# A change to a kernel

A Trainium2 kernel in raw Bass. Each change is traced through the code before it is run; then its result is given, and at the end why.

## The inputs

From the reference program:

~~~python
D_MODEL = 1024
BATCH = 1
SEQ = 256
DEPTH = 2
F32 = jnp.float32
PLE_DIM = 256
EPS = 1e-6
NEG = -1e30
TINY = 1e-30
SSD_W = D_MODEL
SSD_HEAD_DIM = 64
SSD_H = SSD_W // SSD_HEAD_DIM
SSD_G = 2
SSD_HG = SSD_H // SSD_G
SSD_N = 128
SSD_CONV = 5
SSD_XBC = SSD_W + 2 * SSD_G * SSD_N
SSD_CHUNK = 64
HG_W = D_MODEL
HG_HEAD_DIM = 128
HG_H = HG_W // HG_HEAD_DIM
HG_CHUNK = 16
ML_W = D_MODEL
ML_HEAD_DIM = 128
ML_H = ML_W // ML_HEAD_DIM
ML_CHUNK = 64
N_BRANCH = 3
D_FF = 2816
FFN_CONV = 3
IN_SIZES = (SSD_W, SSD_XBC, 2 * SSD_H,
            HG_W, 2 * HG_W, HG_W, HG_W,
            ML_W, ML_W, ML_W, 2 * ML_H, 2 * ML_H, ML_W,
            N_BRANCH * D_MODEL)
N_IN = sum(IN_SIZES)
DEPTH_2 = 1
MIX_WIDTH = D_MODEL
ATTN_WIDTH = MIX_WIDTH // 2
POOL_WIDTH = MIX_WIDTH - ATTN_WIDTH
N_DIFF_HEADS = 4
DIFF_HEAD_DIM = ATTN_WIDTH // (2 * N_DIFF_HEADS)
DIFF_VALUE_DIM = 2 * DIFF_HEAD_DIM
ROT_DIM = DIFF_HEAD_DIM // 4
ROPE_THETA = 500000.0
Q_BLOCK = 128
TOP_K_IN_GROUP = 2
def setup_inputs(seed=0):
    out = dict(first_inputs(seed))
    for name, value in second_inputs(seed + 1).items():
        if name != "x":
            out[name + "_2"] = value
    return out
def setup_inputs(seed=0):
    import zlib
    import numpy as np
    out = dict(_drawn_inputs(seed))
    spreads = {}
    factors = {'ssd_d': 6.849,
     'ssd_norm_g': 3.826,
     'hg_lb_raw': 5.278,
     'hg_norm_g': 6.539,
     'ml_i_bias': 8.0,
     'ml_norm_g': 7.413,
     'norm_ffn_g': 2.998,
     'ffn_conv_b': 3.005,
     'norm1_g_2': 8.0,
     'lambda_q1_2': 8.0,
     'lambda_k1_2': 8.0,
     'lambda_q2_2': 3.501,
     'lambda_k2_2': 8.0,
     'subln_g_2': 8.0,
     'pool_scale_2': 4.29,
     'norm2_g_2': 6.824,
     'b_router_group_2': 8.0,
     'b_router_expert_2': 8.0,
     'final_g_2': 2.957}
    for name, (base, spread) in spreads.items():
        noise = np.random.default_rng([zlib.crc32(name.encode()), seed]).standard_normal(out[name].shape)
        drawn = base * np.exp(spread * noise) if base else spread * noise
        out[name] = jnp.asarray(drawn.astype(out[name].dtype))
    for name, factor in factors.items():
        out[name] = (out[name] * factor).astype(out[name].dtype)
    return out
~~~

## The kernel

This version passes the check below. Parts that the changes do not touch are left out, as marked.

~~~python
from contextlib import ExitStack
import numpy as np
import concourse.bass as bass
from concourse import mybir
F32 = mybir.dt.float32
U32 = mybir.dt.uint32
F32R = mybir.dt.float32r
I32 = mybir.dt.int32
ONE_BITS = 0x3F800000
ALU = mybir.AluOpType
ACT = mybir.ActivationFunctionType
AX_X = mybir.AxisListType.X
# ... lines 13 to 15 left out
KC = D // P
# ... lines 17 to 20 left out
TINY = 1e-30
SSD_H, HG_H, ML_H = 16, 8, 8
SSD_CONV, FFN_CONV = 5, 3
FF = 2816
HG_DELAY = 2
FC = FF // P
UC = 2 * P
UNIT = KC * UC
RING = 4
ERING = 12
E_ONCE = 9
E_TWICE = 6
E_PLACES = E_ONCE + ERING + 1
E_EARLY = 7
GBANKS = 3
KINDS = (["rows"] + ["z"] * 4 + ["xbc"] * 6 + ["hf"] * 8 + ["hq"] * 4 + ["hi"] * 4 + ["hg"] * 4
         + ["mq"] * 4 + ["mk"] * 4 + ["mv"] * 4 + ["mo"] * 4
         + ["gs", "bs"] * 4 + ["gh"] * 4 + ["gm"] * 4 + ["bh"] * 4 + ["bm"] * 4
         + ["out"] * 4 + ["up"] * 22 + ["down"] * 12 + ["ple"] + ["pleg"] * 4)
OF = {k: KINDS.index(k) for k in dict.fromkeys(KINDS)}
PAIRS1 = 3
ADA1 = len(KINDS)
KINDS = KINDS + ["ada"] * (2 * PAIRS1)
UNITS = len(KINDS)
def unit_order():
    out, bh, o = [], OF["bh"], OF["out"]
    ple = OF["ple"]
# ... lines 48 to 55 stand in the diff
            out += [ADA1 + 4, ADA1 + 5]
        elif n == o + 3:
            out.append(ple)
    return out
ORDER = unit_order()
POS = {n: at for at, n in enumerate(ORDER)}
def bank_uses():
    use, out = 0, {}
    for n in ORDER:
        kind = KINDS[n]
        if kind == "ple":
            out[n] = None
        elif kind == "down":
            out[n] = use
# ... lines 70 to 77 stand in the diff
            use += 1
    return out, use
USE, USES = bank_uses()
EARLY = [n for n, kind in enumerate(KINDS) if kind in ("z", "xbc", "hf", "hq", "hi", "hg")]
MID = [n for n, kind in enumerate(KINDS) if kind in ("gh", "gm", "bh", "bm", "out")][2:]
SCAN = [n for n, kind in enumerate(KINDS) if kind in ("mo", "gs")] + [OF["gh"], OF["gh"] + 1]
FIRST_SCAN = [n for n, kind in enumerate(KINDS) if kind in ('mq', 'mk', 'mv')]
SPLIT = EARLY + FIRST_SCAN + SCAN + MID + [n for n, kind in enumerate(KINDS) if kind in ("up", "down", "pleg")]
SPLITS = len(SPLIT)
NTH_SPLIT = {n: i for i, n in enumerate(SPLIT)}
assert UNITS % RING == 0 and USES % GBANKS == 0
USES_PER_BANK = USES // GBANKS
PAR = {}
_at = 0
for _name, _n in (("mix_g", 8), ("conv_w", 60), ("conv_b", 12), ("ssd_d", 8), ("ssd_g", 8), ("hg_g", 8),
                  ("ml_g", 8), ("ffn_g", 8), ("fconv_w", 132), ("fconv_b", 44), ("row_b", 1), ("a_log", 1),
                  ("lb_raw", 32), ("lb_mask", 2), ("p", 512)):
    PAR[_name] = _at
    _at += _n
NPAR = _at
CON = {}
_at = 0
for _name, _n in (("ident", 128), ("ones", 128), ("fw", 512), ("quarters", 1), ("bw", 512), ("mf", 256), ("mb", 256),
                  ("small", 160), ("lev", 256)):
    CON[_name] = _at
    _at += _n
NCON = _at
# ... lines 105 to 139 left out
def constants2():
    c = np.zeros((P, NCON2), np.float32)
    rot_dim = HD2 // 4
    hf = rot_dim // 2
# ... lines 144 to 148 left out
    for base in (0, HD2):
        for i in range(hf):
            ct[base + i], ct[base + i + hf] = cos[:, i], cos[:, i]
            sn[base + i], sn[base + i + hf] = -sin[:, i], sin[:, i]
            rot[base + i + hf, base + i] = 1.0
            rot[base + i, base + i + hf] = 1.0
# ... lines 155 to 183 left out
    def __init__(self, sem, per_layer, credit=0):
        self.sem, self.per, self.credit = sem, per_layer, credit
    def at(self, lay, n):
        return lay * self.per + (self.credit + n)
class Steps:
    def __init__(self, eng, sem):
        self.eng, self.sem, self.n = eng, sem, 0
# ... lines 191 to 195 left out
def program(nc, stream, par_d, con_d, x_d, par2_d, con2_d, out, upto=None):
    ctx = ExitStack()
    with ctx:
# ... lines 199 to 205 left out
        as_r, at = {}, 0
# ... lines 207 to 245 left out
        def flat(at, n):
            return arena[:, at:at + n, :].rearrange("p c s -> p (c s)")
# ... lines 248 to 251 left out
        HF, HQ, HV, HG, HK, HVT = 42, 58, 66, 74, 82, 98
# ... lines 253 to 255 left out
        MQ, MK, MO, MERGED = 106, 114, 66, 122
        MVT, ME, MA, HSUM, GH, GM = 32, (51, 54), (82, 85), 98, 88, 8
        HID, FT, PLE, PLG = 8, (98, 100), 42, 50
        WHI, UHI, HHI, HIDHI = (58, 66, 74), 130, 82, 102
# ... lines 260 to 279 left out
        G = [bank(i) for i in range(GBANKS)]
        four = ctx.enter_context(nc.psum_tensor("banks_by_token", [P, 4, 512], F32))
        A = [four[:, q, :] for q in range(4)] + [bank(GBANKS + 4)]
# ... lines 283 to 346 left out
        def signal(name, per_layer, credit=0):
            return Signal(sem(name), per_layer, credit)
# ... lines 349 to 355 left out
        freed = [signal(f"bank{i}_read", USES_PER_BANK) for i in range(GBANKS)]
# ... lines 357 to 370 left out
        tok_ok = signal("rows_by_token_copied", 1)
        cum_ok = signal("cumulative_sums_ready", 3)
        m_ok = signal("m_rows_ready", 1)
        em_ok = signal("exp_minus_m_ready", 1)
        emT = signal("exp_minus_m_transposed", 1)
        rows_fin = signal("row_scalars_ready", 1)
        xs_ok = signal("xs_ready", 1)
        xT = signal("xs_transposed", 4)
        xT_cp = signal("xs_by_token_copied", 4)
        cb_ok = signal("cb_ready", 2)
        cb_cp = signal("cb_copied", 2)
        bc_in = [sem(f"decay_row_landed{i}") for i in range(4)]
        rows_out = sem("rows_stored")
        SPREADS = (SSD_H + ML_H) // 4
        e_landed += [one.sem for one in (lb_in, lb_exp, nega_exp, sp_abs, sp_ln, rows_ok)]
        E_BASE = [16] * 4 + [0] * (ERING // 2 - 4) + [DEPTH] * (ERING // 2)
        once_landed = [one.sem for one in (rowsT, tok_ok, m_ok, em_ok, emT, rows_fin)]
        once_landed += [xs_ok.sem]
        arg_ok = signal("decay_arguments_ready", SSD_H)
        exp_ok = signal("decays_ready", SSD_H)
        att_ok = signal("ssd_weights_ready", SSD_H)
        y_ok = signal("ssd_sums_ready", SSD_H // 2)
        y_cp = signal("ssd_sums_read", SSD_H // 2)
        yz_ok = signal("ssd_gated", 1)
        ysq = signal("ssd_squares_ready_then_added", 2)
        yss = signal("ssd_square_sums_ready", 1)
        yrs = signal("ssd_rstd_ready", 1)
# ... lines 398 to 404 stand in the diff
        hks = signal("hg_keys_side_by_side", 12)
        hqk = signal("hg_operands_ready", HSTEPS)
        hprod = signal("hg_products_ready", HSTEPS)
        hcp = signal("hg_weights_copied", HSTEPS)
        ho_ok = signal("hg_sums_ready", 4)
        ho_cp = signal("hg_sums_copied", 4)
        hsq = signal("hg_squares_ready", 1)
        hss = signal("hg_square_sums_ready", 1)
        hrs = signal("hg_rstd_ready", 4)
        yh_fin = signal("hg_branch_ready", 1)
        ones_ok = signal("ml_v_ones_set", 1)
        msig = signal("ml_output_gate_ready", 1)
        mqk = signal("ml_qk_ready", ML_H)
        marg = signal("ml_arguments_ready", ML_H)
        mexp = signal("ml_decays_ready", ML_H)
        matt = signal("ml_weights_ready", ML_H)
        mnum = signal("ml_sums_ready", ML_H)
        mh_cp = signal("ml_sums_read", ML_H)
        mcen = signal("ml_centred", 2)
        msq = signal("ml_squares_ready", 2)
        mvar = signal("ml_variance_ready", 2)
        mrs = signal("ml_rstd_ready", 2)
        mhn = signal("ml_normalised", 2)
        mhT = signal("ml_transposed", 4)
        ym_fin = signal("ml_branch_ready", 4)
        merge_ok = signal("merged_ready", 4)
        silu_ok = signal("ffn_silu_ready", 22)
# ... lines 432 to 520 left out
        def win_kept(j):
            b, before = use2(win_unit(j))
            return freed[b].sem, before + 1
        G2 = (UB2 + 5, UB2 + 5, UB2 + 6)
        def evac(lay, unit):
            k = USE[unit]
            s = freed[k % GBANKS]
            return s.sem, s.at(lay, k // GBANKS + 1)
        def last(kind):
            return OF[kind] + KINDS.count(kind) - 1
        sched = [("first_weights", 0), ("norm", 0), ("first_split", 1), ("parts", 0), ("split", 2), ("unit", 0), ("split", 3), ("lb", 0), ("rows", 0)]
        for n in range(1, OF["hf"]):
            sched += ([("split", n + 2)] if n > 1 else []) + [("unit", n)]
            if n == 1:
                sched.append(("silu_c", 0))
            if n == 2:
                sched.append(("keep_h", 0))
            if n in (3, 6, 9):
                sched.append((f"rows{n // 3}", 0))
        sched.append(("silu_x", 0))
        for i in range(22):
            k = i - 3
            if i < 20:
                sched.append(("hi", OF["hf"] + i + 2))
            if 0 <= k < SSD_H:
                sched.append(("bc", k))
            if 0 <= k - 1 < SSD_H:
# ... lines 548 to 564 stand in the diff
                sched.append(("hi", mq + i + 1))
            if i in (17, 19, 21):
                sched.append(("hi", gs + i - 15))
            elif i == 23:
                sched.append(("hi", gh))
            elif 11 <= i <= 15:
                sched.append(("hi", mo + i - 11 if i < 15 else gs))
            sched.append(("products", mq + i))
            k = i - HG_DELAY
# ... lines 574 to 586 stand in the diff
                sched.append(("hclamp_late", i - 3))
            if i == 16:
                sched.append(("msig", 0))
            if i + 1 < 12:
                sched.append(("lo", mq + i + 1))
            if i in (17, 19, 21):
                sched.append(("lo", gs + i - 15))
            elif i == 23:
                sched.append(("lo", gh))
            elif 11 <= i <= 15:
                sched.append(("lo", mo + i - 11 if i < 15 else gs))
            sched.append(("read", mq + i))
            if k - 1 == 8:
                sched.append(("ho", 0))
            if k - 1 == 17:
                sched.append(("ho", 1))
            if k - 2 == 17:
                sched.append(("hnorm", 0))
        sched += [("products", gh), ("split", gh + 1), ("products", gh + 1), ("mlA", 0), ("mlA", 1), ("split", gh + 2), ("read", gh),
                  ("hi", gh + 3), ("read", gh + 1)]
        bh, bm, out_, up = OF["bh"], OF["bm"], OF["out"], OF["up"]
        for i in range(1, 10):
            if i == 2:
                sched.append(("unit", gh + i))
            elif i == 7:
                sched += [("hi", MID[i]), ("unit", gh + i)]
            elif i >= 2:
                sched += [("split", MID[i]), ("unit", gh + i)] if i < 8 else [("products", bh + i - 8)]
            if i == 2:
                sched += [("ada", 1), ("ada_read", 1)]
# ... lines 617 to 620 left out
            if i == 9:
                sched += [("read", bh), ("split", bh + 2)]
# ... lines 623 to 626 left out
            if i == 1:
                sched.append(("lo", gh + 3))
# ... lines 629 to 634 left out
            elif i == 7:
                sched.append(("lo", MID[i]))
# ... lines 637 to 640 left out
        sched += [("hi", bh + 3), ("xhi", (2, range(2))), ("mlcentre", 1), ("mlprime", 0), ("products", bh + 2), ("read", bh + 1),
                  ("lo", bh + 3), ("mlvar", 1), ("mlscale", 1), ("xlo", (2, range(2))), ("products", bh + 3), ("read", bh + 2),
                  ("mlturn", 1), ("split", bm), ("ada", 2), ("xsplit", (2, range(2, 4))), ("ada_read", 2), ("read", bh + 3),
                  ("split", bm + 1)]
        sched += [("split", bm + 2), ("unit", bm), ("ada_cols", 2), ("split", bm + 3), ("unit", bm + 1), ("split", out_), ("unit", bm + 2),
                  ("xsplit", (3, range(3))), ("split", out_ + 1), ("unit", bm + 3), ("xsplit", (3, range(3, 4))), ("split", out_ + 2)]
        sched += [("unit", out_), ("split", out_ + 3), ("unit", out_ + 1), ("square", 0), ("unit", out_ + 2),
                  ("square", 1), ("square", 2), ("sq_add", 0), ("hi", up), ("unit", out_ + 3), ("lo", up), ("square", 3), ("ple_first", 0), ("norm", 1), ("parts", 1), ("split", up + 1), ("unit", OF["ple"])]
        for i in range(24):
            if i < 22:
                sched += [("split", up + i + 2), ("unit", up + i)]
            if 1 <= i < 23:
                sched.append(("hid", i - 1))
            if i >= 2:
                sched.append(("hsplit", i - 2))
        down, pleg = OF["down"], OF["pleg"]
        tail = list(range(down, down + 12)) + list(range(pleg, pleg + 4))
        for at, n in enumerate(tail):
            sched += [("split", m) for m in tail[at + 2:at + 3]]
            sched.append(("unit", n))
            if n < down + 12 and (n - down) % 3 == 2:
                sched.append(("xsplit", (4, [(n - down) // 3])))
            elif n >= pleg:
                sched += [("ple_add", n - pleg), ("next_square", n - pleg)]
                if n == pleg + 2:
                    sched += [("sq_add", 1), ("next_weights", 0), ("next_high", 1)]
        sched += [("next_low", 1), ("next_rows", 0), ("next_sum", 0)]
        SECOND = ("ada", "attn", "dense")
        second = not upto or upto in SECOND
        n_layers = DEPTH if second else 1
        if upto and not second:
# ... lines 672 to 678 stand in the diff
        pick, pickw = (flat(PICKS, 1)[:, at:at + 4 * SLOTS].rearrange("p (i e s) -> p i e s", i=T, e=2) for at in (0, 4 * SLOTS))
        pick2 = flat(PICKS, 1)[:, 0:4 * SLOTS].rearrange("p (i n) -> p i n", i=T)
        xe = flat(XE, 2).rearrange("p (c n) -> p c n", c=KC)
        hte = flat(HTE, 1)[:, 0:4 * SLOTS].rearrange("p (b h s) -> p b h s", b=2, h=2)
        PAIRS = EXPERTS // 2
        h_kept = flat(ONCE_AT[E_TWICE], 8).rearrange("p (q n) -> p q n", q=4)
        wroute = flat(WROUTE, 2)[:, 0:KC * 36].rearrange("p (k n) -> p k n", k=KC)
        route_row, route_bias = small[0:1, 200:236], small[:, 200:236]
        ss_tok, rstd_tok = small[:, 240:242], small[:, 244:246]
        final_gain = rstd[:].rearrange("p a b s -> p (a b s)")
        rows_d = nc.dram_tensor("rows_scratch", (SSD_H + ML_H, 2 * S), F32, kind="Internal").ap()
        block = ctx.enter_context(nc.Block())
        assert 12 == ERING and B2 % RING == 0
        @block.sync
        def _(sp):
            total = n_units if upto and not second else B2 + MOE
            sp.dma_start(con[:, 0:2 * P], con_d[:, 0:2 * P]).then_inc(con_in, 16)
            sp.wait_ge(landed[0], 16)
            for n in range(2, RING):
                sp.dma_start(ring[:, n, :], stream[n]).then_inc(landed[n], 16)
            sp.dma_start(par[:, PAR["p"]:NPAR], par_d[0][:, PAR["p"]:NPAR]).then_inc(con_rest, 16)
            sp.dma_start(con[:, 2 * P:NKEPT], con_d[:, 2 * P:NKEPT]).then_inc(con_rest, 16)
            sp.dma_start(con_layers[:], con_d[:, NKEPT:NCON]).then_inc(con_rest, 16)
            looped = min(total, B2) // RING
            with sp.Fori(1, looped) as i:
                for r in range(RING):
# ... lines 705 to 774 left out
        def _(pool):
# ... lines 776 to 799 left out
            if second:
                pool.wait_ge(unit_done.sem, unit_done.at(DEPTH - 1, POS[last("down")] + 1))
# ... lines 802 to 805 left out
        def _(pe):
# ... lines 807 to 813 left out
            def unit(lay, n):
# ... lines 815 to 829 left out
                use = USE[n]
                bank = G[use % GBANKS]
                if sub == 0 and kind not in ("hi", "mv") and (lay or use >= GBANKS):
                    f = freed[use % GBANKS]
                    pe.wait_ge(f.sem, f.at(lay, use // GBANKS))
# ... lines 835 to 838 left out
                elif kind in ("hi", "mv"):
# ... lines 840 to 842 left out
                    for i in range(T):
                        use = USE[n - late + i]
                        if not late:
                            pe.wait_ge(freed[use % GBANKS].sem, freed[use % GBANKS].at(lay, use // GBANKS))
                        for part, (xx, wx) in enumerate(((uhi, whi), (ulo, whi), (uhi, wlo))):
                            if part == 2 and i == 0:
                                pe.wait_ge(wlo_ok.sem, wlo_ok.at(lay, NTH_SPLIT[n] + 1))
                            for k in range(4):
                                mm = pe.matmul(G[use % GBANKS][:, :], xx[:, 4 * late + k, i * P:(i + 1) * P], wx[:, k, :],
                                               start=(not late and part == k == 0), stop=(late == 1 and part == 2 and k == 3),
                                               skip_group_check=True)
                elif n in NTH_SPLIT:
# ... lines 855 to 865 left out
                    elif kind == "bh":
                        yhi = [chunks_r(YHHI[k // 2] + k % 2, 1)[:, 0, :] for k in range(KC)]
                        xhi, xlo = None, chunks_r(HQ, KC)
# ... lines 869 to 874 left out
                    first = FIRST.get(n)
                    end = kind != "down" or sub == 2
                    if first is not None:
                        late = LATE.get(n, KC)
# ... lines 879 to 943 left out
                mm.then_inc(unit_done.sem, 1)
            def ada_columns(n, b, at):
                pe.wait_ge(ada_cp, n + 1)
                for c in range(4):
                    for g in QUARTERS:
                        mm = pe.matmul(G[b][g:g + 32, c:c + 1], at[:, c * P + g:c * P + g + 32], cn("quarters", 0, 1),
                                       start=True, stop=True)
                mm.then_inc(ada_mm, 1)
            def pair_sum(j):
                pe.wait_ge(sq_added.sem, j + 1)
                mm = pe.matmul(A[4][:, 0:S], ones, arena[:, SQ + 2 * j, :], start=(j == 0), stop=(j == 3))
                if j == 3:
                    mm.then_inc(ss_ready.sem, 1)
            def added_sum(lay, k, ready):
                pe.wait_ge(sq_added.sem, sq_added.at(lay, k + 1))
                pe.matmul(A[4][:, 0:S], ones, arena[:, SQ, :], start=True, stop=False)
                pe.wait_ge(sq_ready.sem, ready)
                for c in (6, 7):
                    mm = pe.matmul(A[4][:, 0:S], ones, arena[:, SQ + c, :], start=False, stop=(c == KC - 1))
                mm.then_inc(ss_ready.sem, 1)
            def turn(src, done, lay, wait):
                for q in range(4):
                    for c in range(4):
                        mm = pe.transpose(A[q][:, c * P:(c + 1) * P],
                                          src[:, q % 2 * 4 + c, q // 2 * P:(q // 2 + 1) * P], ident)
                    mm.then_inc(done.sem, 1)
# ... lines 970 to 982 stand in the diff
                elif kind == "ada_cols":
                    ada_columns(lay * PAIRS1 + k, USE[ADA1 + 2 * k] % GBANKS, ada_rows(ADA_L[k]))
                elif kind == "ple_first":
                    at = POS[OF["ple"]]
                    pe.wait_ge(landed[at % RING], 16 * (lay * (UNITS // RING) + at // RING + 1))
                    pe.wait_ge(ym_fin.sem, ym_fin.at(lay, 4))
                    ple_products(ring[:, at % RING, :], range(1))
                elif kind == "norm":
                    if k:
                        added_sum(lay, 0, sq_ready.at(lay, 8))
                    for j in range(4 if not (k or lay) else 0):
                        pair_sum(j)
                elif kind == "next_rows" and lay + 1 < DEPTH:
                    pe.wait_ge(freed[0].sem, freed[0].at(lay + 1, 0))
                    row_products(lay + 1, range(NEXT_ROWS))
                elif kind == "next_sum":
                    if lay + 1 < DEPTH or not second:
                        added_sum(lay, 1, sq_ready.at(lay + 1, 4))
                elif kind == "rows1":
                    pe.wait_ge(rows_ok.sem, rows_ok.at(lay, 1))
                    for i in range(T):
                        pe.transpose(A[3][:, i * P:i * P + 96], rows[0:96, i * P:(i + 1) * P], ident[0:96, 0:96])
                        mm = pe.transpose(A[3][:, i * P + 96:(i + 1) * P], dtr[0:32, i * P:(i + 1) * P], ident[0:32, 0:32])
                    mm.then_inc(rowsT.sem, 1)
                elif kind == "rows2":
                    pe.wait_ge(con_rest, 48)
# ... lines 1009 to 1064 left out
                elif kind == "ssd_norm":
# ... lines 1066 to 1069 left out
                elif kind == "hgB":
# ... lines 1071 to 1074 left out
                    elif k == 0:
                        pe.wait_ge(hsilu.sem, hsilu.at(lay, 1))
                        pe.wait_ge(yln.sem, yln.at(lay, 1))
                        pe.wait_ge(y_cp.sem, y_cp.at(lay, 8))
                        pe.wait_ge(*evac(lay, last("hi")))
                        pe.wait_ge(*evac(lay, last("hi") - 1))
# ... lines 1081 to 1083 left out
                    if l <= 6:
                        m = 1 << (l - 1) if l else 0
                        w = 64 if l == 6 else 32
                        for i in range(T):
                            for hd in range(4):
                                for g in range(0, P, w):
                                    t = hd * S + i * P + g
                                    q = blocks(qe, 4, t, m, w) if l else flat(HQ + 4 * b, 4)[:, t:t + w]
# ... lines 1092 to 1130 left out
                elif kind == "mlB":
                    if k:
                        pe.wait_ge(matt.sem, matt.at(lay, k))
                    else:
                        pe.wait_ge(hrs.sem, hrs.at(lay, 4))
                        pe.wait_ge(ones_ok.sem, ones_ok.at(lay, 1))
                        for n in (last("mv") - 1, last("mv")):
                            pe.wait_ge(*evac(lay, n))
# ... lines 1139 to 1255 left out
            def out_products(n, ks, first, last):
# ... lines 1257 to 1264 left out
                for c in range(2):
                    for k in ks:
                        mm = pe.matmul(OUT_BANK[n][:, c * S:(c + 1) * S], w[:, k, c * P:(c + 1) * P], arena[:, O2 + k, :],
                                       start=(first and c == 0 and k == ks[0]), stop=(last and k == ks[-1]), skip_group_check=True)
                if last:
# ... lines 1270 to 1279 left out
            if upto == "ada":
# ... lines 1281 to 1591 left out
        def _(act):
            st = Steps(act, act_step)
            def unit(lay, n):
                kind, j = KINDS[n], n - OF[KINDS[n]]
                j = j // 2 if kind in ("gs", "bs") else j
                if kind in ("rows", "bs", "bh", "bm", "out", "down") or kind in ("hi", "mv") and j % 2 == 0:
                    return
                act.wait_ge(unit_done.sem, unit_done.at(lay, POS[n] + 1))
                if kind == "hi":
                    for i in range(T):
                        use = USE[n - 1 + i]
                        act.activation(hvtok[:, i, j // 2 * 512:j // 2 * 512 + 512], G[use % GBANKS][:, :], ACT.Copy)\
                            .then_inc(freed[use % GBANKS].sem, 1)
                    return
                if kind == "mv":
                    for i in range(T):
                        use = USE[n - 1 + i]
                        act.activation(mvtok[:, i, j // 2 * 4:j // 2 * 4 + 4, 0:P],
                                       G[use % GBANKS][:, :].rearrange("p (a s) -> p a s", a=4), ACT.Copy)\
                            .then_inc(freed[use % GBANKS].sem, 1)
# ... lines 1612 to 1617 left out
                bank, f = G[USE[n] % GBANKS], freed[USE[n] % GBANKS]
# ... lines 1619 to 1630 left out
                else:
                    dst = {"z": Z, "hf": HF, "hq": HQ, "hg": HG, "mq": MQ, "mk": MK, "mo": MO,
                           "gs": MERGED, "gh": GH, "gm": GM, "pleg": PLG}[kind]
                    func = {"z": ACT.Silu, "gs": ACT.Sigmoid, "gh": ACT.Sigmoid, "gm": ACT.Sigmoid,
                            "pleg": ACT.Sigmoid}.get(kind, ACT.Copy)
# ... lines 1636 to 1645 left out
            def ada_read(n, b, done, at):
# ... lines 1647 to 1650 left out
            def ada_item(k, lay):
                n = ADA1 + 2 * k + 1
                ada_read(lay * PAIRS1 + k, USE[n] % GBANKS, (unit_done.sem, unit_done.at(lay, POS[n] + 1)), ada_rows(ADA_L[k]))
            def item(kind, k, lay):
                if kind in ("unit", "read"):
                    unit(lay, k)
                elif kind == "ada_read":
# ... lines 1658 to 1672 left out
                elif kind == "silu_c":
                    if lay == 0:
                        act.wait_ge(par2_in, 16)
                        act.activation(mod[:, 64:72], mod[:, 64:72], ACT.Silu).then_inc(cs_ok, 1)
# ... lines 1677 to 1681 left out
                elif kind == "square":
                    act.wait_ge(*evac(lay, OF["out"] + k))
# ... lines 1684 to 1690 left out
                elif kind in ("xsplit", "xhi"):
                    k, pieces = k
                    src, dst = ((HQ, YHHI), (MO, YMHI), (MERGED, MGHI), (None, HHI))[k - 1]
# ... lines 1694 to 1697 left out
                    elif k == 3:
                        act.wait_ge(unit_done.sem, unit_done.at(lay, POS[last("bh")] + 1))
                    for j in pieces:
                        if k == 1:
                            act.wait_ge(mqk.sem, mqk.at(lay, min(2 * j + 2, 6)))
                        elif k == 2:
                            act.wait_ge(ym_fin.sem, ym_fin.at(lay, j + 1))
                        elif k == 3:
                            act.wait_ge(merge_ok.sem, merge_ok.at(lay, j + 1))
                        elif k == 4:
                            act.wait_ge(*evac(lay, OF["down"] + 3 * j + 2))
                        x = flat(src + 2 * j, 2) if src is not None else h[:, 2 * j:2 * j + 2, :].rearrange("p c s -> p (c s)")
                        act.activation(flat_r(dst[j] if k == 1 else dst + 2 * j, 2), x, ACT.Copy).then_inc(uhi_ok.sem, 1)
                elif kind == "lb":
                    act.wait_ge(par_in, 16 * (lay + 1))
                    act.activation(nega[:, 0:1], pc("a_log")[0:32], ACT.Exp).then_inc(nega_exp.sem, 1)
                    act.wait_ge(lb_in.sem, lb_in.at(lay, 1))
                    act.activation(small[:, 48:80], small[:, 16:48], ACT.Exp).then_inc(lb_exp.sem, 1)
                elif kind == "rows":
                    act.wait_ge(sp_abs.sem, sp_abs.at(lay, 1))
                    st.done(act.activation(rtmp[:, 1, :], rtmp[:, 0, :], ACT.Exp, scale=-1.0))
                    st.wait()
                    act.activation(rtmp[:, 0, :], rtmp[:, 1, :], ACT.Ln, bias=1.0).then_inc(sp_ln.sem, 1)
                elif kind == "rows2":
                    act.wait_ge(m_ok.sem, m_ok.at(lay, 1))
                    act.activation(mtmp[:, 0], mtmp[:, 1], ACT.Exp, scale=-1.0).then_inc(em_ok.sem, 1)
                elif kind == "silu_x":
                    act.wait_ge(*evac(lay, last("xbc")))
                    act.activation(flat(XBC, 12), flat(XBC, 12), ACT.Silu).then_inc(xs_ok.sem, 1)
                elif kind == "bc":
                    act.wait_ge(arg_ok.sem, arg_ok.at(lay, k + 1))
# ... lines 1729 to 1740 stand in the diff
                elif kind == "ssd_log":
                    act.wait_ge(yss.sem, yss.at(lay, 1))
                    act.activation(rstd[:, 0].rearrange("p a s -> p (a s)"), A[0][:, :], ACT.Ln, scale=2.0 / D,
                                   bias=eps[:, 0:1]).then_inc(yln.sem, 1)
                elif kind == "ssd_root":
                    act.wait_ge(yln.sem, yln.at(lay, 1))
                    act.activation(rstd[:, 1].rearrange("p a s -> p (a s)"), rstd[:, 0].rearrange("p a s -> p (a s)"), ACT.Exp,
                                   scale=-0.5).then_inc(yrs.sem, 1)
                elif kind == "hgA":
                    b, l = divmod(k, 9)
                    if not 1 <= l <= 6:
                        return
                    if l == 1:
                        act.wait_ge(hqk.sem, hqk.at(lay, k))
                    else:
                        act.wait_ge(hke.sem, hke.at(lay, 7 * b + l - 1))
                    if k >= 2:
                        act.wait_ge(hprod.sem, hprod.at(lay, k - 1))
                    m = 1 << (l - 1)
                    act.activation(flat(KE[b] + k % 2 * 4, 4).rearrange("p (n d j) -> p d n j", d=2, j=m),
                                   sides(HK + 4 * b, 8, 0, m, m), ACT.Copy).then_inc(hks.sem, 1)
                elif kind == "ho":
                    for n in (2 * k, 2 * k + 1):
                        act.wait_ge(ho_ok.sem, ho_ok.at(lay, n + 1))
                        act.activation(flat(HQ + 2 * n, 2), A[4 - n % 2][:, :], ACT.Copy).then_inc(ho_cp.sem, 1)
                elif kind == "hnorm":
                    act.wait_ge(ho_cp.sem, ho_cp.at(lay, 4))
                    act.activation(flat(HE[0], KC), flat(HQ, KC), ACT.Square).then_inc(hsq.sem, 1)
# ... lines 1769 to 1776 left out
                elif kind == "msig":
                    act.wait_ge(*evac(lay, last("mo")))
# ... lines 1779 to 1795 left out
                elif kind in ("split", "hi"):
# ... lines 1797 to 1802 left out
                    elif k == OF["mq"] + 1:
# ... lines 1804 to 1810 left out
                    elif k == OF["up"]:
                        act.wait_ge(unit_done.sem, unit_done.at(lay, POS[last("bh")] + 1))
# ... lines 1813 to 1817 left out
                elif kind == "hid":
                    act.wait_ge(*evac(lay, OF["up"] + k))
                    act.activation(arena[:, FT[k % 2], :], arena[:, FT[k % 2], :], ACT.Silu).then_inc(silu_ok.sem, 1)
# ... lines 1821 to 1859 left out
            def ada_read2(n):
                if n >= 2:
                    act.wait_ge(ada_mm, DEPTH * PAIRS1 + n - 1)
                ada_read(DEPTH * PAIRS1 + n, PAIR_BANK[n][0], done2(PAIR_AT[n] + 1), flat(ADA[n % 2], 2))
# ... lines 1864 to 1887 left out
            if upto == "ada":
# ... lines 1889 to 1945 left out
            def dense():
# ... lines 1947 to 1953 left out
                for j in range(4):
                    act.activation(arena[:, HIDE[0] + j, :], E4[j][:, 0:S], ACT.Silu).then_inc(gate_ok, 1)
# ... lines 1956 to 1970 left out
            def gate_again(e, parity):
                act.wait_ge(unit_done.sem, e * 6 + (B2 + MOE + 8))
                for j in range(4):
                    act.wait_ge(hide_ok, e * 4 + (j + 1))
                    act.activation(arena[:, HIDE[parity] + j, :], E4[j][:, 0:S], ACT.Silu).then_inc(gate_ok, 1)
            def gate(r, c):
# ... lines 1977 to 1979 left out
                act.activation(arena[0:64, SGE, :], G[0][0:64, 0:S], ACT.Silu).then_inc(sg_ok, 1)
# ... lines 1981 to 2019 left out
        def _(dve):
# ... lines 2021 to 2023 left out
            def taps(lay, n, width, wn, chans, dsts):
                bank, f = G[USE[n] % GBANKS], freed[USE[n] % GBANKS]
                offs = [j for j in range(width) if j != width // 2]
                for a, j in enumerate(offs):
                    d = j - width // 2
                    lo, hi = max(0, -d), S - max(0, d)
                    for c in range(2):
                        if a:
                            st.wait(back=1)
                        o = arena[:, dsts[c], lo:hi]
                        ins = stt(o, bank[:, c * S + lo + d:c * S + hi + d], pc(wn, chans[c] * width + j), o,
# ... lines 2035 to 2040 left out
            def unit(lay, n):
# ... lines 2042 to 2056 left out
                bank, f = G[USE[n] % GBANKS], freed[USE[n] % GBANKS]
                if kind == "rows":
                    tt(rows[:, :], bank[0:96, 0:S], rstd[0:96, 1, 0, :], ALU.mult).then_inc(f.sem, 1)
                    dve.wait_ge(*evac(lay, n))
# ... lines 2061 to 2065 left out
                elif kind == "bs":
                    dve.wait_ge(*evac(lay, n - 1))
                    tt(flat(MERGED + 2 * j, 2), bank[:, :], flat(MERGED + 2 * j, 2), ALU.mult).then_inc(f.sem, 1)
                else:
                    g = {"bh": GH, "bm": GM}[kind] + 2 * j
                    if j == 0:
                        dve.wait_ge(*evac(lay, last("gm")))
                    tt(flat(g, 2), bank[:, :], flat(g, 2), ALU.mult).then_inc(f.sem, 1)
                    dve.wait_ge(*evac(lay, n))
# ... lines 2075 to 2080 left out
            def decay_args(k, lay, e, spread, col, ready):
                w, row = flat(e, 3), flat(spread, 2)
                for i, d, lo, hi, at, mask in ((0, 0, 0, 256, 0, cn("mf", 0, 256)), (0, 1, 0, 128, 256, cn("mb", 128, 256)),
                                               (1, 0, 128, 256, 384, cn("mf", 0, 128)), (1, 1, 0, 256, 512, cn("mb", 0, 256))):
                    ins = stt(w[:, at:at + hi - lo], row[:, d * S + lo:d * S + hi], ntok[:, i, col(d):col(d) + 1], mask,
# ... lines 2086 to 2110 left out
            def item(kind, k, lay):
                if kind in ("unit", "read"):
                    unit(lay, k)
# ... lines 2114 to 2144 left out
                elif kind == "ada_cols":
                    n, b = lay * PAIRS1 + k, USE[ADA1 + 2 * k] % GBANKS
                    dve.wait_ge(ada_mm, n + 1)
                    V.tensor_copy(mod[:, 4 * n:4 * n + 4], G[b][:, 0:4]).then_inc(freed[b].sem, 1)
                elif kind in ("xsplit", "xlo"):
                    k, pieces = k
                    at, hi = ((HQ, YHHI), (MO, YMHI), (MERGED, MGHI), (None, HHI))[k - 1]
                    for j in pieces:
# ... lines 2153 to 2157 left out
                        ins = tt(low, x, flat_r(hi[j] if k == 1 else hi + 2 * j, 2).bitcast(F32), ALU.subtract)
# ... lines 2159 to 2265 left out
                elif kind == "ssd_add":
# ... lines 2267 to 2278 left out
                elif kind == "hclamp":
                    dve.wait_ge(hsig.sem, hsig.at(lay, 1))
# ... lines 2281 to 2283 left out
                elif kind == "hclamp_late":
                    if k == 0:
                        dve.wait_ge(hsig.sem, hsig.at(lay, 2))
# ... lines 2287 to 2290 left out
                elif kind == "hgK":
                    dve.wait_ge(yss.sem, yss.at(lay, 1))
                    tt(flat(KE[k] + k * 4, 4), flat(HK + 4 * k, 4), flat(HK + 8 + 4 * k, 4), ALU.add).then_inc(hqk.sem, 1)
                elif kind == "hgQ":
                    dve.wait_ge(hsilu.sem, hsilu.at(lay, 1))
                    st.wait()
                    q = flat(HQ + 4 * k, 4).rearrange("p (d n) -> p d n", d=1).broadcast_to([P, 2, 4 * S])
                    tt(two(QE[k], 4, 0, 0, 4 * S), two(HF + 4 * k, 8, 0, 0, 4 * S)[:, ::-1, :], q, ALU.mult).then_inc(hqk.sem, 1)
                elif kind == "hgA":
# ... lines 2300 to 2302 left out
                    if l < 2:
                        dve.wait_ge(hprod.sem, hprod.at(lay, k))
                        item("hgQ" if l else "hgK", b, lay)
# ... lines 2306 to 2339 left out
                            ins = V.copy_predicated(o, mask.broadcast_to([P, 8, 32]), src)
                        if l == 5:
                            st.done(ins)
                            st.wait()
                            if b:
                                dve.wait_ge(ho_ok.sem, ho_ok.at(lay, 2))
                            for i in range(T):
                                src = flat(HSMALL, 1).rearrange("p (i a g s) -> p i a g s", i=T, a=4, g=1)[:, i]
                                ins = V.tensor_copy(hatt[:, i, :, i * P:(i + 1) * P].rearrange("p a (g s) -> p a g s", g=4),
                                                    src.broadcast_to([P, 4, 4, 32]))
                        ins.then_inc(hcp.sem, 1)
                        return
                    for i in range(T):
                        j = 1 - i if l == 8 else i
                        o = hatt[:, i, :, j * P:(j + 1) * P]
                        if l == 8:
                            ins = V.tensor_copy(o, A[k % 2 * 2 + i][:, :].rearrange("p (a s) -> p a s", a=4))
                        else:
                            mask = cn("lev", (l - 6) * P, (l - 5) * P).bitcast(U32).rearrange("p (a g s) -> p a g s", a=1, g=2)
                            src = A[k % 2 * 2][:, :].rearrange("p (i a g s) -> p i a g s", i=T, a=4, g=1)[:, i]
                            ins = V.copy_predicated(o.rearrange("p a (g s) -> p a g s", g=2), mask.broadcast_to([P, 4, 2, 64]),
                                                    src.broadcast_to([P, 4, 2, 64]))
                    ins.then_inc(hcp.sem, 1)
                elif kind == "hnorm":
                    for c in range(KC):
                        dve.wait_ge(hrs.sem, hrs.at(lay, c // 2 + 1))
                        ins = stt(arena[:, HQ + c, :], arena[:, HQ + c, :], pc("hg_g", c), arena[:, HE[1] + c, :],
# ... lines 2367 to 2372 stand in the diff
                        dve.wait_ge(matt.sem, matt.at(lay, k - 1))
                    dve.wait_ge(bc_in[k % 4], 16 * (lay * SPREADS + SSD_H // 4 + k // 4 + 1))
                    decay_args(k, lay, ME[k % 2], MSPREAD[k % 4], lambda d: 32 + 8 * d + k, marg)
                elif kind == "mlB":
                    dve.wait_ge(mexp.sem, mexp.at(lay, k + 1))
                    dve.wait_ge(mqk.sem, mqk.at(lay, k + 1))
                    if k >= 2:
                        dve.wait_ge(mnum.sem, mnum.at(lay, k - 1))
                    e, w = flat(ME[k % 2], 3), flat(MA[k % 2], 3)
                    for at, src, n in ((0, 0, 256), (256, 0, 128), (384, S + 128, 128), (512, S, 256)):
                        ins = stt(w[:, at:at + n], e[:, at:at + n], float(P) ** -0.5, A[2][:, src:src + n], ALU.mult, ALU.mult)
                    ins.then_inc(matt.sem, 1)
                elif kind == "mlC":
                    dve.wait_ge(mnum.sem, mnum.at(lay, k + 1))
                    den = small[:, 0:4].rearrange("p (i d) -> p i d", i=T)
                    for i in range(T):
                        ins = V.tensor_copy(den[:, i, :], A[3 + i][:, 0:258].rearrange("p (d e) -> p d e", d=2)[:, :, P])
                    st.done(ins)
                    st.wait()
                    st.done(stt(small[:, 4:8], small[:, 0:4], -1.0, small[:, 0:4], ALU.mult, ALU.max))
                    st.wait()
                    st.done(tt(small[:, 8:12].rearrange("p (i d) -> p i d", i=T), small[:, 4:8].rearrange("p (i d) -> p i d", i=T),
                               etok[:, :, :, k], ALU.max))
                    st.wait()
                    st.done(V.reciprocal(small[:, 12:16], small[:, 8:12]))
                    st.wait()
                    for i in range(T):
# ... lines 2400 to 2439 left out
                elif kind in ("split", "lo"):
# ... lines 2441 to 2452 left out
                elif kind == "ple_add":
                    dve.wait_ge(*evac(lay, OF["pleg"] + k))
# ... lines 2455 to 2475 left out
            for k in range(PAIRS1):
                dve.wait_ge(*evac(DEPTH - 1, ADA1 + 2 * k))
# ... lines 2478 to 2498 left out
            if upto == "ada":
                return
            W = S + 16
            pa = flat(PADA, 5)[:, 0:4 * W].rearrange("p (g w) -> p g w", g=4)
            pb = flat(PADB, 5)[:, 0:4 * W].rearrange("p (g w) -> p g w", g=4)
            def pool_means():
# ... lines 2505 to 2510 left out
                src, dst, lo = pb, pa, 1
                for g in range(4):
# ... lines 2513 to 2520 left out
                    hi = W - lo if g else W
                    st.done(tt(dst[:, g + 1:4, lo + k:hi - k], src[:, g + 1:4, lo:hi - 2 * k], src[:, g + 1:4, lo + 2 * k:hi], ALU.add))
                    st.wait()
                    src, dst, lo = dst, src, lo + k
# ... lines 2525 to 2830 left out
def layer_units(i, lay, ada):
    sizes = (("z", D), ("xbc", 1536), ("dt", 32), ("hq", D), ("hf", 2 * D), ("hi", D), ("hg", D), ("mq", D), ("mk", D),
             ("mv", D), ("mi", 16), ("mf", 16), ("mo", D), ("gates", 3 * D))
    seg, at = {}, 0
# ... lines 2835 to 2842 left out
    parts = [packed] + [(units_by_token if k in ("hi", "mv") else units)(seg[k])
                             for k in ("z", "xbc", "hf", "hq", "hi", "hg", "mq", "mk", "mv", "mo")]
# ... lines 2845 to 2852 left out
    parts.append(ada[2 * PAIRS1 * lay:2 * PAIRS1 * (lay + 1)])
# ... lines 2854 to 2929 left out
~~~

## The check

Each version is built for the chip and then run in the instruction-level simulator with its race detector on. The run must end, and the outputs must be finite and agree with the reference within bounds. A version can fail by a data race, a semaphore race, a deadlock, NaN or inf, wrong values, a read of memory that it has not written, or a refusal by the build. The simulator fills memory that was never written with NaN and refuses most reads of bytes that still belong to an earlier tile.

## Change 1, to the kernel above

~~~diff
--- before.py
+++ after.py
@@ -48,8 +48,8 @@
     for n in range(ADA1):
         if n != ple:
             out.append(n)
-        if n == OF["mv"]:
-            out += [ADA1, ADA1 + 1]
+        if n in (OF["mv"], OF["mv"] + 1):
+            out.append(ADA1 + n - OF["mv"])
         elif n == OF["gh"] + 2:
             out += [ADA1 + 2, ADA1 + 3]
         elif n == bh + 3:
@@ -70,8 +70,8 @@
             if (n - OF["down"]) % 3 == 2:
                 use += 1
         elif kind == "ada":
-            out[n] = use
-            if (n - ADA1) % 2:
+            out[n] = out.get(n - 1, use) if (n - ADA1) % 2 else use
+            if (n - ADA1) % 2 == 0:
                 use += 1
         else:
             out[n] = use
@@ -398,7 +398,8 @@
         yln = signal("ssd_logs_ready", 1)
         ys_fin = signal("ssd_branch_ready", 1)
         hsig = signal("hg_sigmoids_ready", 2)
-        hsilu = signal("hg_silus_ready", 1)
+        hsilu = signal("hg_queries_ready", 1)
+        hgate = signal("hg_gate_ready", 1)
         once_landed += [hsilu.sem, yz_ok.sem]
         HSTEPS = 18
         hke = signal("hg_keys_ready", 14)
@@ -548,17 +549,21 @@
                 sched.append(("seg", k - 1))
             if i < 20:
                 sched.append(("lo", OF["hf"] + i + 2))
+            if i == 19:
+                sched.append(("hsig", 0))
             if i < 20:
                 sched.append(("unit", OF["hf"] + i))
             if i == 1:
                 sched.append(("xs_turn", 0))
             if i == 2:
                 sched.append(("cb", 0))
+            if i == 20:
+                sched.append(("hsilu", 0))
             if 0 <= k - 2 < SSD_H:
                 sched.append(("y", k - 2))
         mq = OF["mq"]
-        sched += [("hsig", 0), ("products", mq), ("products", mq + 1), ("ssd_norm", 0), ("hsig", 1), ("hsilu", 0), ("read", mq), ("hi", mq + 2),
-                  ("hclamp", 0), ("ssd_add", 0), ("hgK", 0), ("lo", mq + 2), ("ssd_log", 0), ("hgQ", 0), ("read", mq + 1)]
+        sched += [("products", mq), ("products", mq + 1), ("ssd_norm", 0), ("hi", mq + 2), ("read", mq), ("hclamp", 0),
+                  ("ssd_add", 0), ("lo", mq + 2), ("hgK", 0), ("hsig", 1), ("ssd_log", 0), ("hgQ", 0), ("read", mq + 1)]
         gh, gs, mo = OF["gh"], OF["gs"], OF["mo"]
         for i in range(2, 24):
             if i + 1 < 12:
@@ -574,13 +579,17 @@
             if 0 <= k < HSTEPS:
                 sched += [("hgA", k), ("hgB", k)]
             if i == 8:
-                sched += [("ada", 0), ("ada_read", 0)]
+                sched.append(("ada_first", 0))
+            if i == 9:
+                sched += [("ada_second", 0), ("ada_read", 0)]
             if i == 2:
                 sched.append(("ssd_root", 0))
-            if i == 9:
+            if i == 10:
                 sched.append(("ada_cols", 0))
             if i == 11:
                 sched.append(("ssd_scale", 0))
+            if i == 13:
+                sched.append(("hsilu", 1))
             if 0 <= k - 1 < HSTEPS:
                 sched.append(("hgC", k - 1))
             if 3 <= i <= 7:
@@ -672,7 +681,8 @@
             cut = [i for i, s in enumerate(sched) if s[0] == upto][-1]
             sched = sched[:cut + 1]
         in_order = [m for k, n in sched for m in
-                    ([n] if k in ("unit", "products") else [ADA1 + 2 * n, ADA1 + 2 * n + 1] if k == "ada" else [])]
+                    ([n] if k in ("unit", "products") else [ADA1 + 2 * n, ADA1 + 2 * n + 1] if k == "ada" else
+                     [ADA1 + 2 * n] if k == "ada_first" else [ADA1 + 2 * n + 1] if k == "ada_second" else [])]
         n_units = len(in_order)
         assert in_order == ORDER[:n_units] and (upto and not second or n_units == UNITS)
         utok = flat(UTOK, 8).rearrange("p (i n) -> p i n", i=T)
@@ -970,13 +980,13 @@
             def item(kind, k, lay):
                 if kind in ("unit", "products"):
                     unit(lay, k)
-                elif kind == "ada":
+                elif kind in ("ada", "ada_first", "ada_second"):
                     if k == 0:
                         pe.wait_ge(cs_ok, 1)
                     use = USE[ADA1 + 2 * k]
-                    if lay or use >= GBANKS:
+                    if (lay or use >= GBANKS) and kind != "ada_second":
                         pe.wait_ge(freed[use % GBANKS].sem, freed[use % GBANKS].at(lay, use // GBANKS))
-                    for m in range(2):
+                    for m in {"ada": (0, 1), "ada_first": (0,), "ada_second": (1,)}[kind]:
                         at = POS[ADA1 + 2 * k + m]
                         pe.wait_ge(landed[at % RING], 16 * (lay * (UNITS // RING) + at // RING + 1))
                         ada_products(ring[:, at % RING, :].rearrange("p (k m) -> p k m", k=KC), m, use % GBANKS)
@@ -1729,12 +1739,16 @@
                     act.activation(flat(SE[k % 2], 3), flat(SE[k % 2], 3), ACT.Exp).then_inc(exp_ok.sem, 1)
                 elif kind == "hsig":
                     if k == 0:
-                        act.wait_ge(*evac(lay, last("hg")))
+                        act.wait_ge(*evac(lay, last("hf")))
                     act.activation(halves(HK, k), halves(HF, k), ACT.Sigmoid, scale=-1.0)
                     act.activation(halves(HF, k), halves(HF, k), ACT.Sigmoid).then_inc(hsig.sem, 1)
                 elif kind == "hsilu":
-                    act.activation(flat(HQ, KC), flat(HQ, KC), ACT.Silu)
-                    act.activation(flat(HG, KC), flat(HG, KC), ACT.Silu).then_inc(hsilu.sem, 1)
+                    if k:
+                        act.wait_ge(*evac(lay, last("hg")))
+                        act.activation(flat(HG, KC), flat(HG, KC), ACT.Silu).then_inc(hgate.sem, 1)
+                    else:
+                        act.wait_ge(*evac(lay, last("hq")))
+                        act.activation(flat(HQ, KC), flat(HQ, KC), ACT.Silu).then_inc(hsilu.sem, 1)
                 elif kind == "ssd_norm":
                     act.wait_ge(yz_ok.sem, yz_ok.at(lay, 1))
                     act.activation(flat(XBC, KC), flat(Z, KC), ACT.Square).then_inc(ysq.sem, 1)
@@ -2367,6 +2381,7 @@
                                   ALU.mult, ALU.mult)
                     st.done(ins)
                     st.wait()
+                    dve.wait_ge(hgate.sem, hgate.at(lay, 1))
                     tt(flat(HQ, KC), flat(HQ, KC), flat(HG, KC), ALU.mult).then_inc(yh_fin.sem, 1)
                 elif kind == "mlA":
                     if k >= 2:
~~~

### Trace

1. The diff, hunk by hunk.
 - `unit_order`: ADA1 now follows `mv` and ADA1+1 follows `mv+1` (indices of the weight ring, `POS`).
 - `bank_uses`: the second unit of an ada pair takes its partner's use; `use` advances on the first unit (`USE`, banks `G[0..2]`).
 - Semaphores: `hsilu` is renamed, and `hgate` is added with one count per layer.
 - First schedule loop: `hsig 0` moves to i == 19, `hsilu 0` to i == 20 (arena HF, HK, HQ).
 - The list before the second loop is reordered.
 - Second loop: `ada_first` at i == 8, `ada_second` and `ada_read` at i == 9, `ada_cols` from 9 to 10, `hsilu 1` at 13.
 - `in_order` learns the two new kinds.
 - The PE item splits `ada`; `ada_second` skips the wait on `freed`.
 - The ACT items `hsig` and `hsilu` get other waits; the Silu over HG increments `hgate`.
 - DVE `hnorm` waits for `hgate`.

2. Indices. The kinds before `mv` number 1 + 4 + 6 + 8 + 4 + 4 + 4 + 4 + 4 = 39, so `OF["mv"]` = 39 and `OF["mq"]` = 31, hence mv = mq + 8. The new order reads 39, ADA1, 40, ADA1+1, 41, 42. In the schedule, i = 8 gives `products 39` then `ada_first`; i = 9 gives `products 40` then `ada_second`; i = 10 gives `products 41`. These agree, and the other pairs still stand together, so `assert in_order == ORDER[:n_units]` holds here.

3. Bank uses. Each of the 39 units before `mv` takes one use, so USE[39] = 39. ADA1 gets 40 and advances. Unit 40 gets 41. ADA1+1 gets `out.get(n - 1, use)` = 40 and does not advance. Units 41 and 42 get 42 and 43. The total is as before, since each pair takes one use either way, so `USES % GBANKS == 0` is not disturbed. Banks by use: 39 on bank 0, 40 on bank 1, 41 on bank 2, 42 on bank 0, 43 on bank 1.

4. Do the interleaved accumulations disturb each other? The pair 39 and 40 is by token: `use = USE[n - late + i]` for two values of i writes uses 39 and 41, banks 0 and 2. The ada pair accumulates in bank 1. The Trainium skill's PSUM page says that a first matmul clears written bits only in its own 2 KiB bank, so `ada_first` between the halves of mv leaves the halves intact, and the second half of mv leaves bank 1 intact. Closed by the three distinct banks. `ada_second` needs no `freed` wait either, since it continues the use that `ada_first` waited for.

5. Who frees bank 1 after use 40? The printed increment is in the DVE item `ada_cols`: `dve.wait_ge(ada_mm, n + 1)`, then `V.tensor_copy(mod[:, 4 * n:4 * n + 4], G[b][:, 0:4]).then_inc(freed[b].sem, 1)`. `ada_mm` is raised by the PE's `ada_columns`, which first waits `pe.wait_ge(ada_cp, n + 1)`. So use 40 is freed only after the PE itself has executed the item `ada_cols`. The body of `ada_read` is left out, but one increment per use is what `evac` expects: its target is `k // GBANKS + 1`.

6. Who next needs bank 1? At i = 10 the PE issues `products` for unit 41, which is mv with j = 2, the first half of the second pair. The readers fix the halves: ACT returns for even j and on odd j reads `USE[n - 1 + i]`, so unit 41 has `late` = 0. Its loop takes USE[41] = 42 and USE[42] = 43. For i = 1 it executes `pe.wait_ge(freed[use % GBANKS].sem, freed[use % GBANKS].at(lay, use // GBANKS))`: bank 1, target 43 // 3 = 14 in layer 0. The uses on bank 1 before 43 are 1, 4, ..., 40, which is fourteen, and `freed` has no credit. So the target includes the release of use 40.

7. Does `ada_cols` stand before that wait on the PE's stream? Within one trip of the second loop, `sched.append(("products", mq + i))` comes first, then `hgA`/`hgB`, and only then `if i == 10: sched.append(("ada_cols", 0))`. At i = 10 the PE therefore meets unit 41 before `ada_cols`. Formerly `ada_cols` was at i = 9, one trip ahead of unit 41. Now the PE waits for freed[1] ≥ 14 with freed[1] at 13; the fourteenth increment waits on `ada_mm` ≥ 1, which comes from `ada_columns` behind the waiting instruction. The engine reads one instruction stream; the PE reorder that the Trainium skill describes pulls only LDWEIGHTS ahead of matmuls and lets no later matmul pass an earlier one. The cycle is closed.

8. Could another increment make up the count? Uses 39 and 41, freed by ACT at `read 40`, are on banks 0 and 2. Use 43's own release follows its matmuls. No printed increment reaches bank 1 in between.

9. The split of `hsilu`. HQ is silu'd after `evac(lay, last("hq"))`, and `hgQ` and `hgB` wait for `hsilu`, which now covers HQ alone; both use HQ. HG is read in the printed code by `hnorm`, which now has `dve.wait_ge(hgate.sem, hgate.at(lay, 1))` before the multiply. The ACT wait on the last hg is met long before i = 13. That closes.

10. `hsig 0` at i == 19 waits for `evac(lay, last("hf"))`; the hf units are i = 0 to 7, so its input is there. It writes HK (82 on) earlier than before, while the SSD heads still run. The places of the SSD scratch buffers are left out, so whether HK meets one of them stays undecided. The reordered list moves `read mq` behind `hi mq+2`; unit 33 needs use 30, not 31, so no wait turns around there.

11. Weighing. The cycle of steps 5 to 7 occurs on every schedule in layer 0: unit 41 waits for a bank whose release depends on a PE item placed after it. The open question over HK is only possible and rests on unseen lines. The forecast is a deadlock at `products mq + 10`, with PE, then ACT and DVE, stopping.

Verdict before the run: it deadlocks (chance of passing: 3 in 100).

### Result

The version deadlocked.

~~~text
DeadlockException: Deadlock detected!
simulate(): machine quiescent with 34 timeline(s) still parked — deadlock:
  core 0 I-15994: parked on SemWait { wait: SyncWait { sync_type: semaphore, id: 117, ant_name: Some("unit_done"), wait_mode: sem_ge_imm, wait_value: Some(45), wait_reg: None }, receive_overhead_ns: 8 }
  core 0 I-18414: parked on SemWait { wait: SyncWait { sync_type: semaphore, id: 205, ant_name: Some("modulation_columns_ready"), wait_mode: sem_ge_imm, wait_value: Some(1), wait_reg: None }, receive_overhead_ns: 7 }
  core 0 I-21571: parked on SemWait { wait: SyncWait { sync_type: semaphore, id: 117, ant_name: Some("unit_done"), wait_mode: sem_ge_reg, wait_value: None, wait_reg: Some("SP_tmp_64") }, receive_overhead_ns: 0 }
  core 0 I-2792: parked on SemWait { wait: SyncWait { sync_type: semaphore, id: 119, ant_name: Some("bank1_read"), wait_mode: sem_ge_imm, wait_value: Some(14), wait_reg: None }, receive_overhead_ns: 29 }
[cut]
~~~

## Trying a fix

Step 7 found it: bank1_read waits for 14 at unit 41 while modulation_columns_ready waits for 1, which only the PE item behind unit 41 supplies. The repair must place ("ada_cols", 0) after ada_read and before products 41; the end of trip 9's ada items does both.

~~~diff
--- before.py
+++ after.py
@@ -585,5 +585,5 @@
             if i == 2:
                 sched.append(("ssd_root", 0))
-            if i == 10:
+            if i == 9:
                 sched.append(("ada_cols", 0))
             if i == 11:
~~~

In trip 9 the order becomes ada_second, ada_read, ada_cols, and unit 41 follows in trip 10, so the release of use 40 no longer stands behind its waiter. ACT's read needs only PE items already issued. The split pair and the later Silu stay. The remaining risk is a race the deadlock hid, mainly the earlier write of HK at i == 19 over scratch whose places are left out; it weighs less than the closed cycle. Chance of passing: 75 in 100.

The patched version passed the check.

The run confirms that `ada_cols` at i == 9 ends the deadlock and that no race or wrong value behind it shows in the check; the patched version was not run on a chip. The patch cures the fault. It gives up the trip between `ada_read` and `ada_cols`; the head of trip 10, before `products`, would likely keep part of it, untested. That "modulation_columns_ready" is `ada_mm` is inferred, since the line that names the semaphore is left out; the target of 1 fits `dve.wait_ge(ada_mm, n + 1)` with n = 0.

## Why change 1 failed

The rule that decides the case is in the code: an engine executes its waits in the order of its own stream, so an item of its own that a release depends on must not stand behind its wait for that release. Before the change `ada_cols` stood at i == 9, one trip ahead of unit 41, and that placement alone protected the wait.

A chip would hang too (not run): the Trainium skill's TensorE page keeps matmuls in program order, and its hang page names unsatisfiable waits.

The trace in hindsight. The forecast was right. Step 7 decided it, resting on the uses of step 3 and the target of step 6. Step 5 relied on the left-out body of `ada_read` only for there being no further release; the message agrees. Step 10's doubt over HK rested on left-out places; the patched version keeps that move of `hsig` and passed, which settles it for the simulator alone.

To carry over. When an accumulation is moved between units that rotate through banks, compute for each later unit every bank it waits for, including both uses of a by-token pair, and check that the engine's own item leading to that bank's release comes earlier in its stream.
